# A change to a kernel

A Trainium2 kernel in raw Bass. Each change is traced through the code before it is run; then its result is given, and at the end why.

## The inputs

From the reference program:

~~~python
D_MODEL = 1024
BATCH = 1
SEQ = 2048
DEPTH = 1
MIX_WIDTH = D_MODEL
GROUP_WIDTH = MIX_WIDTH // 4
ATTN_HEADS = 4
ATTN_QK_DIM = GROUP_WIDTH // ATTN_HEADS // 2
ATTN_V_DIM = 2 * ATTN_QK_DIM
Q_BLOCK = 128
CONF_KERNEL = 31
SHORT_KERNEL = 3
POOL_WINDOWS = (2, 4, 8, 16)
POOL_GROUPS = len(POOL_WINDOWS)
POOL_GROUP_DIM = GROUP_WIDTH // POOL_GROUPS
D_FF = 4 * D_MODEL
EPS = 1e-6
N_MOD = 6
A_QK = ATTN_HEADS * 2 * ATTN_QK_DIM
A_V = ATTN_HEADS * ATTN_V_DIM
B_IN = 2 * GROUP_WIDTH
C_IN = 3 * GROUP_WIDTH
D_IN = GROUP_WIDTH
IN_WIDTH = 2 * A_QK + A_V + B_IN + C_IN + D_IN
IN_SPLITS = (A_QK, 2 * A_QK, 2 * A_QK + A_V, 2 * A_QK + A_V + B_IN, 2 * A_QK + A_V + B_IN + C_IN)
kernel_name = 'hybrid_parallel_headgroup_adaln_trunk'
_drawn_inputs = setup_inputs
def setup_inputs(seed: int = 0) -> dict:
    key = jax.random.key(seed)
    ks = jax.random.split(key, 24)
    f32 = jnp.float32
    nrm = lambda k, shape, sd: jax.random.normal(k, shape, f32) * sd
    L = DEPTH
    return {
        'x': nrm(ks[0], (BATCH, SEQ, D_MODEL), 1.0),
        'c': nrm(ks[1], (BATCH, D_MODEL), 1.0),
        'w_ada': nrm(ks[2], (L, D_MODEL, N_MOD * D_MODEL), D_MODEL ** -0.5),
        'b_ada': nrm(ks[3], (L, N_MOD * D_MODEL), 0.02),
        'norm1_g': 1.0 + nrm(ks[4], (L, D_MODEL), 0.02),
        'norm2_g': 1.0 + nrm(ks[5], (L, D_MODEL), 0.02),
        'w_in': nrm(ks[6], (L, D_MODEL, IN_WIDTH), D_MODEL ** -0.5),
        'w_out': nrm(ks[7], (L, MIX_WIDTH, D_MODEL), MIX_WIDTH ** -0.5),
        'q_norm_g': 1.0 + nrm(ks[8], (L, ATTN_QK_DIM), 0.02),
        'k_norm_g': 1.0 + nrm(ks[9], (L, ATTN_QK_DIM), 0.02),
        'lam_params': nrm(ks[10], (L, 4, ATTN_QK_DIM), 0.1),
        'attn_sub_g': 1.0 + nrm(ks[11], (L, ATTN_V_DIM), 0.02),
        'conf_dw_w': nrm(ks[12], (L, CONF_KERNEL, GROUP_WIDTH), CONF_KERNEL ** -0.5),
        'conf_dw_b': nrm(ks[13], (L, GROUP_WIDTH), 0.02),
        'conf_ln_g': 1.0 + nrm(ks[14], (L, GROUP_WIDTH), 0.02),
        'conf_ln_b': nrm(ks[15], (L, GROUP_WIDTH), 0.02),
        'short_conv_w': nrm(ks[16], (L, SHORT_KERNEL, GROUP_WIDTH), SHORT_KERNEL ** -0.5),
        'pool_w': nrm(ks[17], (L, POOL_GROUPS, POOL_GROUP_DIM, POOL_GROUP_DIM), POOL_GROUP_DIM ** -0.5),
        'pool_scale': 1.0 + nrm(ks[18], (L, GROUP_WIDTH), 0.1),
        'w_ff1': nrm(ks[19], (L, D_MODEL, D_FF), D_MODEL ** -0.5),
        'w_ff2': nrm(ks[20], (L, D_FF, D_MODEL), D_FF ** -0.5),
    }
def setup_inputs(seed=0):
    import zlib
    import numpy as np
    out = dict(_drawn_inputs(seed))
    spreads = {}
    factors = {'norm1_g': 3.268,
     'norm2_g': 14.17,
     'q_norm_g': 23.894,
     'k_norm_g': 22.683,
     'lam_params': 8.0,
     'attn_sub_g': 64.0,
     'conf_dw_b': 64.0,
     'conf_ln_g': 64.0,
     'conf_ln_b': 64.0,
     'pool_scale': 8.0}
    for name, (base, spread) in spreads.items():
        noise = np.random.default_rng([zlib.crc32(name.encode()), seed]).standard_normal(out[name].shape)
        drawn = base * np.exp(spread * noise) if base else spread * noise
        out[name] = __import__('jax').numpy.asarray(drawn.astype(out[name].dtype))
    for name, factor in factors.items():
        out[name] = (out[name] * factor).astype(out[name].dtype)
    return out
~~~

## The kernel

This version passes the check below. Parts that the changes do not touch are left out, as marked.

~~~python
from contextlib import ExitStack
import concourse.bass as bass
from concourse import mybir
F32 = mybir.dt.float32
F32R = mybir.dt.float32r
ALU = mybir.AluOpType
ACT = mybir.ActivationFunctionType
AX = mybir.AxisListType
P = 128
SEQ = 2048
D = 1024
DC = D // P
NT = SEQ // P
HALF = SEQ // 2
HT = HALF // P
BLK = 512
NB = HALF // BLK
GW = 256
GC = GW // P
D_FF = 4 * D
HEADS, QKD, VD = 4, 32, 64
MAPS = 2 * HEADS
SCALE = QKD ** -0.5
LAM_INIT = 0.2
EPS = 1e-6
TAPS = 31
STAPS = 3
POOL_HALO = 16
NEG = -1.0e30
Q0, K0, V0, VAL0, GATE0, BG0, CG0, XC0, UD0 = range(0, 9 * GW, GW)
ITEMS = [("q", Q0), ("k", K0), ("v", V0), ("gate", GATE0), ("val", VAL0), ("ud", UD0),
         ("cg", CG0), ("xc", XC0), ("bg", BG0)]
NI = len(ITEMS)
ITEM = DC * GW
KC_OUT = 4
FG = D_FF // GW
C_ITEMS = KC_OUT + 2 * FG
BROADCASTS = 10
# ... lines 39 to 44 left out
    def ln(h, b):
        return [("ln", h, b, s) for s in (0, 1)]
# ... lines 47 to 54 left out
UNITS = NT * HEADS
STEPS = UNITS + 7
def fills_of(u):
    out = [("stack", u // HEADS + 1, u % HEADS)] if u // HEADS + 1 < NT else []
    return out + [("att", j, f) for j in range(NT // 4) for f in range(GC) if u == 16 * j + 21 + f]
FILLS = [("stack", 0, f) for f in range(4)] + [x for u in range(STEPS) for x in fills_of(u)]
FILL_NO = {x: n for n, x in enumerate(FILLS)}
def fills_at(u):
    return [FILL_NO[x] for x in fills_of(u)]
def splits_at(u):
    return [(n, a) for n in range(1, NT) for a in range(2) if u == max(0, 4 * n - 6 + 2 * a)]
def sc_chunks(i):
    n = (i + 1) * P
    return [(c0, min(BLK, n - c0)) for c0 in range(0, n, BLK)]
def at_groups(u):
    n = u // HEADS + 1
    return [(k0, min(4, n - k0)) for k0 in range(0, n, 4)]
def running(counts):
    out = [0]
    for n in counts:
        out.append(out[-1] + n)
    return out
SC_NO = running(2 * len(sc_chunks(u // HEADS)) for u in range(UNITS))
AT_NO = running(len(at_groups(u)) for u in range(UNITS))
def trunk(nc, x, c, w_ada, b_ada, norm1_g, norm2_g, w_in, w_out, q_norm_g, k_norm_g, lam_params,
# ... lines 80 to 82 left out
    with ctx:
        KB = 1024
        base = 16512
        def sb(name, kb, shape, dt=F32):
            return nc.alloc_sbuf_tensor_at("sb_" + name, shape, dt, offset=base + int(kb * KB))
        def sem(name):
            return ctx.enter_context(nc.semaphore(name))
        qkv_d = nc.dram_tensor("qkv_scratch", (SEQ, 3 * GW), F32).ap()
        mix_d = nc.dram_tensor("mix_scratch", (D, SEQ), F32).ap()
        ident = sb("ident", 0, [P, P])
        ident_r = sb("ident_r", 0.5, [P, P], F32R)
        mask_r = sb("mask_r", 1, [P, P], F32R)
        ones_mean = sb("ones_mean", 1.5, [P, P])
# ... lines 96 to 140 left out
        table2 = sb("table2", 183.5, [R_END2, P])
        k_stack = sb("k_stack", 14, [P, MAPS, SEQ], F32R)
        scores = [sb(f"scores{s}", 94 + 16 * s, [P, 2, SEQ]) for s in range(3)]
        v_sb = sb("v_sb", 150, [P, NT, GW])
# ... lines 145 to 165 left out
        psum = ctx.enter_context(nc.psum_tensor("ps", [P, 8, BLK], F32))
        ps_t = psum[:, 0:2, :].rearrange("p a b -> p (a b)").rearrange("p (k t) -> p k t", t=P)
        tab_ld, bc_ld, dve_chain, act_chain, pool_chain = [sem(n) for n in (
            "tab_ld", "bc_ld", "dve_chain", "act_chain", "pool_chain")]
# ... lines 170 to 194 left out
        split_hi, split_lo, x_fill, x_read = [sem(n) for n in ("split_hi", "split_lo", "x_fill", "x_read")]
        sc_mm, sc_read, max_ready, exp_done, a_ready = [sem(n) for n in (
            "sc_mm", "sc_read", "max_ready", "exp_done", "a_ready")]
        at_mm, at_ready, pv_mm, pv_done, o_read = [sem(n) for n in (
            "at_mm", "at_ready", "pv_mm", "pv_done", "o_read")]
# ... lines 200 to 209 left out
        OUTS = projections()
        OUT_NO = {o: n for n, o in enumerate(OUTS)}
        def bank(o):
            return psum[:, (2, 3, 4, 7)[o % 4], :]
        def chan_no(h, cc, b):
            return (h * NB + b) * GC + cc
# ... lines 216 to 237 left out
        def used(w):
            h, i = divmod(w, NI)
            if i < 3:
                last = ("v", h, HT - 2, 0) if i == 2 else ("qk", h, HT - 1, 0)
            else:
                last = (ITEMS[i][0], h, GC - 1, NB - 1)
            return proj_ready, OUT_NO[last] + 1
        def qk_turn(n):
            return n // 2 * 3 + n % 2
        def v_turn(h, t):
            return (h * HT + t) // 2 * 3 + 2
        def slot_of_qk(n):
            return qk_turn(n) % 2
        def slot_of_v(h, t):
            return v_turn(h, t) % 2
        def stores_before_qk(n):
            return qk_turn(n) // 2
        def stores_before_v(h, t):
            return v_turn(h, t) // 2
        def stores_of_stage(n, short):
            return (2 * NB * GC * (n // (NB * GC)) + NB * GC * short + n % (NB * GC)) // 2
        def heads_tails(a):
            if a == 0:
                return q_split[:, :, 0:2, :], q_split[:, :, 2:4, :]
            return k_split[:, :, 0:4:2, :], k_split[:, :, 1:4:2, :]
        def mix_buf(n):
            return mix_early[n % 2] if n in (HT, HT + 1) else mix_in[n % 2]
        def wo_slot(hc, i):
            return i if hc else (i + 1) % 4
        def wo_raw(hc, i):
            return w_raw_x[i - 1] if hc == 0 and i in (1, 2) else w_raw
        def loaded(w):
            return w_ld, (w - 1) * 16
        def wo_loaded(hc, i):
            if hc == 0 and i < 3:
                return (wx_ld[i - 1], 16) if i else (w_ld, (2 * NI + 1) * 16)
            return loaded(2 * NI + hc * C_ITEMS + i)
        def by_k8(a):
            return a.rearrange("p (k n) -> p k n", k=DC)
        def by_k2(a):
            return a.rearrange("p (k n) -> p k n", k=2)
        def f32(ap):
            return ap.bitcast(F32)
        block = ctx.enter_context(nc.Block())
        @block.sync
        def _(sp):
            def rows(src):
                return src.rearrange("o (a p) -> (o a) p", p=P)
# ... lines 286 to 291 left out
            def load_small():
                sp.wait_ge(const_ready, 1)
                for g in range(4):
                    r = 64 * (g % 2)
                    sp.dma_start(pool_blk[r:r + 64, g // 2, r:r + 64], pool_w[0, g, :, :]).then_inc(bc_ld, 16)
                for dst, src in ((gain_qk[:, 0, :], q_norm_g[0, :]), (gain_qk[:, 1, :], k_norm_g[0, :]),
                                 (gain_sub[:, :], attn_sub_g[0, :]), (lam_in[:, :, :], lam_params[0, :, :]),
                                 (gate_row[:, 0, :], b_ada[0, 2 * D:3 * D]), (gate_row[:, 1, :], b_ada[0, 5 * D:6 * D])):
                    sp.dma_start(dst, src.partition_broadcast(P)).then_inc(bc_ld, 16)
            def raw_free(w):
                sp.wait_ge(whi_ready, w)
                sp.wait_ge(wlo_ready, w)
            def load_w_in(w):
                if w:
                    raw_free(w)
                c0 = ITEMS[w % NI][1]
                sp.dma_start(by_k8(w_raw[:, :]), w_in_v[:, :, c0:c0 + GW]).then_inc(w_ld, 16)
# ... lines 309 to 318 left out
            def load_x(n):
                if n >= 2:
                    sp.wait_ge(xt_ready, n - 1)
                sp.dma_start(x_in[n % 2][:, :], x_v[:, n, :]).then_inc(x_ld[n % 2], 16)
            def load_ada(h, k):
                if h * DC + k:
                    sp.wait_ge(ada_used, h * DC + k)
                gate0, norm0 = (2 + 3 * h) * D, (3 + h) * D
                sp.dma_start(ada[:, 0:D], w_ada_v[:, k, gate0:gate0 + D]).then_inc(ada_ld, 16)
                sp.dma_start(ada[:, D:2 * D], w_ada_v[:, k, norm0:norm0 + D]).then_inc(ada_ld, 16)
            def store_qk(n):
                sp.wait_ge(qk_ready, n + 1)
                s = slot_of_qk(n)
                sp.dma_start(qkv_v[:, n, 0:2 * GW], qkv_out[s][:, :]).then_inc(qkv_st[s], 16)
            def store_v(h, t):
                s = slot_of_v(h, t)
                sp.wait_ge(v_ready, h * HT // 2 + t // 2 + 1)
                sp.dma_start(qkv_v[:, h * HT + t:h * HT + t + 2, 2 * GW:3 * GW],
                             qkv_out[s][:, :].rearrange("p (t d) -> p t d", t=2)).then_inc(qkv_st[s], 16)
            def store_mixer(h, chunk, ready):
                for b in range(NB):
                    for cc in range(GC):
                        n = chan_no(h, cc, b)
                        t0 = h * HALF + b * BLK
                        sp.wait_ge(ready, n + 1)
                        sp.dma_start(mix_v[:, chunk + cc, t0:t0 + BLK], stage[n % 2][:, :]).then_inc(stage_st[n % 2], 16)
            def store_ln(h):
                sp.wait_ge(lnout_ready, GC * NB * (h + 1))
                sp.dma_start(mix_v[:, 2:4, h * HALF:(h + 1) * HALF], acc[:, :, :]).then_inc(ln_st, 16)
            def store_turn(n):
                store_qk(n)
                if n % 2:
                    store_v(n // HT, n % HT - 1)
# ... lines 352 to 395 left out
            def load_w_out(hc, i):
                w = 2 * NI + hc * C_ITEMS + i
                raw = wo_raw(hc, i)
                if raw is w_raw:
                    raw_free(w if hc or i == 0 else w - 2)
                sp.dma_start(by_k2(raw[:, :]), w_out_v[:, 2 * i:2 * i + 2, :]).then_inc(wo_loaded(hc, i)[0], 16)
            def load_mix(n):
                if n % HT >= 2:
                    sp.wait_ge(mix_ready, n - 1)
                sp.dma_start(mix_buf(n)[:, :, :], mix_v[:, :, n * P:(n + 1) * P]).then_inc(mix_ld[n % 2], 16)
# ... lines 406 to 414 left out
            def store_out(hc, t):
                sp.wait_ge(ff2_read, (hc + 1) * FG * 2 * HT - 2 * (HT - 1 - t))
                sp.dma_start(out_v[:, hc * HT + t, :], x_new[:, t, :]).then_inc(out_st, 16)
            def store_att(j):
                sp.wait_ge(x_read, FILL_NO["att", j, 1] + 1)
                sp.dma_start(mix_v[:, 0:2, j * BLK:(j + 1) * BLK], att_t[j % 2][:, :, :]).then_inc(attt_st[j % 2], 16)
            for j in range(NT // 4 - 1):
                store_att(j)
            for s in range(2):
                sp.wait_ge(attt_st[s], 16)
            sp.wait_ge(sc_mm, SC_NO[UNITS])
            for n in (0, 1):
                load_mix(n)
# ... lines 428 to 457 left out
                def load_ff(g):
                    w = 2 * g + (w0 + KC_OUT)
                    raw_free(w)
                    sp.dma_start(by_k8(w_raw[:, :]), w_ff1_v[:, :, bass.ds(g * GW, GW)]).then_inc(w_ld, 16)
                    raw_free(w + 1)
                    sp.dma_start(by_k2(w_raw[:, :]), w_ff2_v[:, bass.ds(g * 2, 2), :]).then_inc(w_ld, 16)
# ... lines 464 to 474 left out
            def link(ins):
                links[0] += 1
                ins.then_inc(pool_chain, 1)
                pool.wait_ge(pool_chain, links[0])
# ... lines 479 to 487 left out
            def norm_gain(n):
                pool.wait_ge(qn_ready, n + 1)
                v = qkv_out[slot_of_qk(n)][:, :].rearrange("p (a m d) -> p a m d", a=2, d=QKD)
                if n == 0:
                    pool.wait_ge(bc_ld, 16 * BROADCASTS)
                pool.tensor_tensor(out=v[:, 0], in0=v[:, 0], op=ALU.mult,
                                   in1=gain_qk[:, 0:1, :].to_broadcast([P, MAPS, QKD]))
                pool.tensor_tensor(out=v[:, 1], in0=v[:, 1], op=ALU.mult,
                                   in1=gain_qk[:, 1:2, :].to_broadcast([P, MAPS, QKD])).then_inc(qk_ready, 1)
# ... lines 497 to 509 left out
            def ln_out(h):
                for b in range(NB):
                    for cc in range(GC):
                        pool.wait_ge(lnsig_ready, chan_no(h, cc, b) + 1)
                        y = acc[:, cc, b * BLK:(b + 1) * BLK]
                        pool.tensor_tensor(out=y, in0=y, in1=ln_sig[h][:, :], op=ALU.mult).then_inc(lnout_ready, 1)
# ... lines 516 to 524 left out
            def split_tail(n, a):
                pool.wait_ge(split_hi, 2 * n + a + 1)
                hi, lo = heads_tails(a)
                src = qk_in[n % 2][:, a, :].rearrange("p (m o d) -> p m o d", o=1, d=QKD).to_broadcast([P, MAPS, 2, QKD])
                pool.tensor_tensor(out=lo, in0=src, in1=f32(hi), op=ALU.subtract).then_inc(split_lo, 1)
# ... lines 530 to 540 left out
        def _(act):
            A = nc.scalar.activation
            def w_head(w, s, ready, before, raw=w_raw):
                act.wait_ge(*ready)
                if before is not None:
                    act.wait_ge(*before)
                A(w_hi[s][:, :], raw[:, :], ACT.Copy).then_inc(whi_ready, 1)
            def w_in_head(w):
                w_head(w, w % 3, (w_ld, 16 * (w + 1)), used(w - 3) if w >= 3 else None)
            def rms_root(n):
                act.wait_ge(ms_ready, n + 1)
                A(stat[:, 4 * (n % 2) + 3:4 * (n % 2) + 4], stat[:, 4 * (n % 2) + 2:4 * (n % 2) + 3],
                  ACT.Sqrt, bias=eps_col).then_inc(rms_ready, 1)
            def modulate(n, tmp, gain, shift):
                act.wait_ge(xt_ready, n + 1)
                if n:
                    act.wait_ge(h_ready, n)
                for k in range(DC):
                    last = A(tmp[:, k, :], ps_t[:, k, :], ACT.Identity, scale=gain[:, k:k + 1], bias=shift[:, k:k + 1])
                last.then_inc(hmod_ready, 1)
            def h_head(n, tmp):
                act.wait_ge(hmod_ready, n + 1)
                t = n % HT
                A(h_hi[:, :, t * P:(t + 1) * P], tmp[:, :, :], ACT.Copy).then_inc(hhi_ready, 1)
            act.wait_ge(const_ready, 1)
            A(ident_r[:, :], ident[:, :], ACT.Copy)
            A(mask_r[:, :], h_tmp[:, 0, :], ACT.Copy).then_inc(act_chain, 1)
            act.wait_ge(tab_t, 1)
            A(col1[:, :], psum[:, 0, 0:R_END1], ACT.Copy).then_inc(tab_col, 1)
            A(col2[:, :], psum[:, 1, 0:R_END2], ACT.Copy).then_inc(tab_col, 1)
            act.wait_ge(tab_col, 2)
            A(silu_c[:, :], col1[:, R_C:R_B], ACT.Sigmoid).then_inc(sigc_ready, 1)
# ... lines 573 to 582 left out
            def qk_square(n):
                o = OUT_NO["qk", n // HT, n % HT, 0]
                act.wait_ge(proj_ready, o + 1)
                if n:
                    act.wait_ge(qss_ready, n)
                A(qk_sq[:, :], bank(o), ACT.Square).then_inc(qsq_ready, 1)
                act.wait_ge(qss_ready, n + 1)
                if n:
                    act.wait_ge(qn_ready, n)
                A(small[:, 48:64], small[:, 32:48], ACT.Sqrt, bias=eps_col, scale=1.0 / QKD).then_inc(qrms_ready, 1)
# ... lines 593 to 608 left out
            def each_block(kind, h, evacuate):
                for b in range(NB):
                    for cc in range(GC):
                        o = OUT_NO[kind, h, cc, b]
                        act.wait_ge(proj_ready, o + 1)
                        evacuate(o, cc, b, chan_no(h, cc, b))
            def to_ud(o, cc, b, n):
                if n >= GC:
                    act.wait_ge(halo_saved, n - GC + 1)
                A(ud[:, cc, POOL_HALO:], bank(o), ACT.Copy).then_inc(ud_ready, 1)
            def to_gated(func):
                def evacuate(o, cc, b, n):
                    A(gated[:, cc, b * BLK:(b + 1) * BLK], bank(o), func).then_inc(gated_ready, 1)
                return evacuate
            def to_pool_stage(o, cc, b, n):
                if n >= 2:
                    act.wait_ge(stage_st[n % 2], 16 * stores_of_stage(n, False))
                A(stage[n % 2][:, :], bank(o), ACT.Copy, scale=col1[:, R_PSC + cc:R_PSC + cc + 1]).then_inc(poolout_ready, 1)
            def copy_v(h, t):
                o, s = OUT_NO["v", h, t, 0], slot_of_v(h, t)
                act.wait_ge(proj_ready, o + 1)
                if stores_before_v(h, t):
                    act.wait_ge(qkv_st[s], 16 * stores_before_v(h, t))
                A(qkv_out[s][:, :], bank(o), ACT.Copy).then_inc(v_ready, 1)
# ... lines 633 to 676 left out
            def split_head(n, a):
                hi, lo = heads_tails(a)
                if a == 0:
                    act.wait_ge(qk_ld[n % 2], 16 * (n // 2 + 1))
                if n:
                    act.wait_ge(x_fill, FILL_NO["stack", n - 1, 2 * a + 1] + 1)
                src = qk_in[n % 2][:, a, :].rearrange("p (m o d) -> p m o d", o=1, d=QKD).to_broadcast([P, MAPS, 2, QKD])
                A(hi, src, ACT.Copy).then_inc(split_hi, 1)
            def read_fill(x):
                kind, i, f = FILLS[x]
                act.wait_ge(x_fill, x + 1)
                if kind == "stack":
                    m0, src = 4 * (f % 2), psum[:, 7, :].rearrange("p (m t) -> p m t", m=4)
                    dst = q_stack[i % 2][:, m0:m0 + 4, :] if f < 2 else k_stack[:, m0:m0 + 4, i * P:(i + 1) * P]
                else:
                    if i >= 2 and f == 0:
                        act.wait_ge(attt_st[i % 2], 16)
                    src, dst = psum[:, 7, :], att_t[i % 2][:, f, :]
                A(dst, src, ACT.Copy).then_inc(x_read, 1)
            def exps(u):
                i, s = u // HEADS, u % 3
                n = (i + 1) * P
                act.wait_ge(max_ready, u + 1)
                for m in range(2):
                    A(scores[s][:, m, 0:n], scores[s][:, m, 0:n], ACT.Exp, scale=SCALE, bias=bst[:, s, 10 + m:11 + m],
                      accum_out=bst[:, s, 12 + m:13 + m]).then_inc(exp_done, 1)
            def read_at(u, part):
                if not 0 <= u < UNITS:
                    return
                for g, (k0, nk) in list(enumerate(at_groups(u)))[part]:
                    gn = AT_NO[u] + g
                    act.wait_ge(at_mm, gn + 1)
                    if gn >= 2:
                        act.wait_ge(pv_mm, gn - 1)
                    A(a_t[gn % 2][:, 0:nk * P], psum[:, 4 + gn % 2, 0:nk * P], ACT.Copy).then_inc(at_ready, 1)
            def wo_head(hc, i, before):
                w_head(2 * NI + hc * C_ITEMS + i, wo_slot(hc, i), wo_loaded(hc, i), before, wo_raw(hc, i))
            def mix_head(n):
                act.wait_ge(mix_ld[n % 2], 16 * (n // 2 + 1))
                t = n % HT
                A(h_hi[:, :, t * P:(t + 1) * P], mix_buf(n)[:, :, :], ACT.Copy).then_inc(mixhi_ready, 1)
# ... lines 718 to 721 left out
            for u in range(STEPS):
# ... lines 723 to 734 left out
                if u == UNITS + 1:
                    act.wait_ge(sc_mm, SC_NO[UNITS])
                    mix_head(0)
                    mix_head(1)
                if u == UNITS + 4:
                    wo_head(0, 0, (at_mm, AT_NO[UNITS]))
            for hc in range(2):
# ... lines 742 to 764 left out
                def ff1_head(g, q, first=False):
                    w = 2 * g + (w0 + KC_OUT)
                    w_head(w, 2 * q, loaded(w),
                           all_w_out if first else (ff1_mm, 4 * g + (4 * FG * hc - 4)))
                def ff2_head(g, q, first=False):
                    w = 2 * g + (w0 + KC_OUT + 1)
                    w_head(w, 2 * q + 1, (w_folded, g + (hc * FG + 1)),
                           all_w_out if first else (ff2_mm, 16 * g + (16 * FG * hc - 16)))
                ff1_head(0, 0, True)
                modulate(NT + n0 + HT - 1, h_tmp2, gain2, shift2)
                h_head(NT + n0 + HT - 1, h_tmp2)
                ff2_head(0, 0, True)
                act.wait_ge(h_ready, NT + n0 + HT)
                def group(g, q, first=False, ahead=None):
                    if ahead is None:
                        ahead = (lambda: ff1_head(g + 1, 1 - q, first), lambda: ff2_head(g + 1, 1 - q, first))
                    def relu(f):
                        F = 4 * g + (4 * FG * hc + f)
                        act.wait_ge(ff1_mm, F + 1)
                        if not first:
                            act.wait_ge(u_ready, F - 3)
                        A(relu_t[f][:, :], psum[:, 2 + f % 2, :], ACT.Relu).then_inc(relu_ready, 1)
                    def u_head(f):
                        F = 4 * g + (4 * FG * hc + f)
                        b, j = f // 2, f % 2
                        act.wait_ge(sq_ready, F + 1)
                        if not first:
                            act.wait_ge(ff2_mm, 16 * g + (16 * FG * hc - 16 + 8 * b + 8))
                        A(u_hi[:, j, b * BLK:(b + 1) * BLK], relu_t[f][:, :], ACT.Copy).then_inc(uhi_ready, 1)
# ... lines 794 to 802 left out
                    u_head(3)
                group(0, 0, first=True)
                group(1, 1)
                with act.Fori(1, FG // 2 - 1) as it:
# ... lines 807 to 812 left out
        def _(dve):
            V = nc.vector
            links = [0]
            def mark(ins):
                links[0] += 1
                ins.then_inc(dve_chain, 1)
                return links[0]
            def link(ins):
                dve.wait_ge(dve_chain, mark(ins))
            def mean_square(n, src):
                s = 4 * (n % 2)
                V.bn_stats(bn[:, 0, :], src[:, 0:BLK])
                link(V.bn_stats(bn[:, 1, :], src[:, BLK:D]))
                link(V.bn_aggr(stat[:, s:s + 2], bn[:, :, :].rearrange("p a b -> p (a b)")))
                V.scalar_tensor_tensor(out=stat[:, s + 2:s + 3], in0=stat[:, s:s + 1], scalar=stat[:, s:s + 1],
                                       in1=stat[:, s + 1:s + 2], op0=ALU.mult, op1=ALU.add).then_inc(ms_ready, 1)
            def normalise(n, src, dst):
                s = 4 * (n % 2)
                dve.wait_ge(rms_ready, n + 1)
                link(V.reciprocal(stat[:, 8:9], stat[:, s + 3:s + 4]))
                V.tensor_scalar(dst, src, stat[:, 8:9], None, ALU.mult).then_inc(xn_ready, 1)
            def h_tail(n, tmp):
                t = n % HT
                dve.wait_ge(hhi_ready, n + 1)
                tok = slice(t * P, (t + 1) * P)
                V.tensor_tensor(out=h_lo[:, :, tok], in0=tmp[:, :, :], in1=f32(h_hi[:, :, tok]),
                                op=ALU.subtract).then_inc(h_ready, 1)
            def w_tail(w, s, raw=w_raw):
                dve.wait_ge(whi_ready, w + 1)
                V.tensor_tensor(out=w_lo[s][:, :], in0=raw[:, :], in1=f32(w_hi[s][:, :]),
                                op=ALU.subtract).then_inc(wlo_ready, 1)
            def w_in_tail(w):
                w_tail(w, w % 3)
            def w_fold(w):
                dve.wait_ge(*loaded(w))
                V.tensor_tensor(out=by_k2(w_raw[:, :]), in0=by_k2(w_raw[:, :]), op=ALU.mult,
                                in1=gate_row[:, 1:2, :].to_broadcast([P, 2, D])).then_inc(w_folded, 1)
            def columns(rows, n, tmp):
                blocks = tmp.rearrange("p (m c) -> p m c", c=P)
                link(V.tensor_tensor(out=blocks, in0=rows.rearrange("p a n -> p (a n)").rearrange("p (m c) -> p m c", c=P),
                                     in1=ident[:, :].rearrange("p (o c) -> p o c", o=1).to_broadcast([P, n, P]), op=ALU.mult))
                link(V.tensor_reduce(out=diag_sum[:, 0:n], in_=blocks, axis=AX.X, op=ALU.add))
# ... lines 855 to 878 left out
            dve.wait_ge(mod1_mm, 1)
            columns(psum[:, 2:6, :], 2 * DC, ada_first[0][:, :])
            V.tensor_tensor(out=shift1[:, :], in0=diag_sum[:, 0:DC], in1=col1[:, R_B:R_B + 8], op=ALU.add)
            link(V.tensor_tensor(out=gain1[:, :], in0=diag_sum[:, DC:2 * DC], in1=col1[:, R_B + 8:R_B + 16], op=ALU.add))
# ... lines 883 to 888 left out
            def qk_sums(n):
                dve.wait_ge(qsq_ready, n + 1)
                V.tensor_reduce(out=small[:, 32:48], in_=qk_sq[:, :].rearrange("p (a d) -> p a d", d=QKD),
                                axis=AX.X, op=ALU.add).then_inc(qss_ready, 1)
            def qk_normalise(n):
                s = slot_of_qk(n)
                dve.wait_ge(qrms_ready, n + 1)
                link(V.reciprocal(small[:, 64:80], small[:, 48:64]))
                if stores_before_qk(n):
                    dve.wait_ge(qkv_st[s], 16 * stores_before_qk(n))
                r = small[:, 64:80].rearrange("p (a o) -> p a o", o=1).to_broadcast([P, 2 * MAPS, QKD])
                V.tensor_tensor(out=qkv_out[s][:, :].rearrange("p (a d) -> p a d", d=QKD),
                                in0=bank(OUT_NO["qk", n // HT, n % HT, 0]).rearrange("p (a d) -> p a d", d=QKD),
                                in1=r, op=ALU.mult).then_inc(qn_ready, 1)
# ... lines 903 to 924 left out
            def pump(taps, n):
                for _ in range(n):
                    next(taps, None)
            def layer_norm(h, b):
                blk = slice(b * BLK, (b + 1) * BLK)
                o = OUT_NO["ln", h, b, 0]
                dve.wait_ge(proj_ready, o + 1)
                V.tensor_tensor(out=acc[:, 0, blk], in0=acc[:, 0, blk], in1=bank(o), op=ALU.subtract)
                V.tensor_tensor(out=acc[:, 1, blk], in0=acc[:, 1, blk], in1=bank(o), op=ALU.subtract).then_inc(lnd_ready, 1)
                dve.wait_ge(lnsd_ready, h * NB + b + 1)
                link(V.reciprocal(ln_rs[h][:, :], ln_rs[h][:, :]))
                V.tensor_tensor(out=acc[:, 0, blk], in0=acc[:, 0, blk], in1=ln_rs[h][:, :], op=ALU.mult)
                V.tensor_tensor(out=acc[:, 1, blk], in0=acc[:, 1, blk], in1=ln_rs[h][:, :], op=ALU.mult).then_inc(lnz_ready, 1)
# ... lines 938 to 954 left out
            def in_prod(h, cc, b):
                o = OUT_NO["xc", h, cc, b]
                dve.wait_ge(proj_ready, o + 1)
                dve.wait_ge(gated_ready, (2 * h + 1) * NB * GC + GC * b + cc + 1)
                V.tensor_tensor(out=prod[:, cc, STAPS - 1 + b * BLK:STAPS - 1 + (b + 1) * BLK], in0=bank(o),
                                in1=gated[:, cc, b * BLK:(b + 1) * BLK], op=ALU.mult).then_inc(prod_ready, 1)
            def short(h, cc, b):
                n = chan_no(h, cc, b)
                y = stage[n % 2][:, :]
                dve.wait_ge(stage_st[n % 2], 16 * stores_of_stage(n, True))
                for j in range(STAPS):
                    w = col2[:, R_SW + GC * j + cc:R_SW + GC * j + cc + 1]
# ... lines 967 to 974 left out
            def read_modulation(h):
                dve.wait_ge(ada_used, DC * (h + 1))
                V.tensor_tensor(out=gate_row[:, h, :], in0=gate_row[:, h, :],
                                in1=psum[:, 5:7, :].rearrange("p a n -> p (a n)"), op=ALU.add)
                columns(psum[:, 0:2, :], DC, h_tmp[:, :, :].rearrange("p k t -> p (k t)"))
                r = R_B + (3 + h) * DC
                if h == 0:
                    V.tensor_tensor(out=shift2[:, :], in0=diag_sum[:, 0:DC], in1=col1[:, r:r + DC], op=ALU.add).then_inc(mod2_ready, 1)
                else:
                    link(V.tensor_tensor(out=gain2[:, :], in0=diag_sum[:, 0:DC], in1=col1[:, r:r + DC], op=ALU.add))
                    V.scalar_tensor_tensor(out=gain2[:, :], in0=gain2[:, :], scalar=1.0, in1=col1[:, R_N2:R_DWB],
                                           op0=ALU.add, op1=ALU.mult).then_inc(mod2_ready, 1)
# ... lines 987 to 1058 left out
            def read_scores(u):
# ... lines 1060 to 1063 left out
                for m in range(2):
                    for ch, (c0, n) in enumerate(sc_chunks(i)):
                        r = SC_NO[u] + m * nch + ch
                        dve.wait_ge(sc_mm, r + 1)
                        V.tensor_scalar(scores[s][:, m, c0:c0 + n], psum[:, r % 4, 0:n], 1.0, None, ALU.mult, ALU.max,
                                        accum_out=bst[:, s, 4 * m + ch:4 * m + ch + 1]).then_inc(sc_read, 1)
                dve.wait_ge(sc_read, SC_NO[u + 1])
                link(V.tensor_reduce(out=bst[:, s, 8:10], axis=AX.X, op=ALU.max,
                                     in_=bst[:, s, 0:8].rearrange("p (m c) -> p m c", m=2)[:, :, 0:nch]))
                V.tensor_scalar(bst[:, s, 10:12], bst[:, s, 8:10], -SCALE, None, ALU.mult).then_inc(max_ready, 1)
            def combine(u):
                i, s = u // HEADS, u % 3
                n = (i + 1) * P
                dve.wait_ge(exp_done, 2 * (u + 1))
                link(V.reciprocal(bst[:, s, 14:16], bst[:, s, 12:14]))
                link(V.scalar_tensor_tensor(out=bst[:, s, 16:17], in0=bst[:, s, 12:13], scalar=bst[:, s, 15:16],
                                            in1=lam_neg, op0=ALU.mult, op1=ALU.mult))
                V.scalar_tensor_tensor(out=scores[s][:, 0, 0:n], in0=scores[s][:, 1, 0:n], scalar=bst[:, s, 16:17],
                                       in1=scores[s][:, 0, 0:n], op0=ALU.mult, op1=ALU.add).then_inc(a_ready, 1)
                link(V.tensor_copy(inv_s[:, u % 4:u % 4 + 1], bst[:, s, 14:15]))
            def read_o(u):
                i, hd = u // HEADS, u % HEADS
                dve.wait_ge(pv_mm, AT_NO[u + 1])
                V.tensor_scalar(att[:, i, hd * VD:(hd + 1) * VD], psum[:, 6, 0:VD],
                                inv_s[:, u % 4:u % 4 + 1], None, ALU.mult).then_inc(o_read, 1)
            def mix_tail(n):
                tok = slice(n % HT * P, (n % HT + 1) * P)
                dve.wait_ge(mixhi_ready, n + 1)
                V.tensor_tensor(out=h_lo[:, :, tok], in0=mix_buf(n)[:, :, :], in1=f32(h_hi[:, :, tok]),
                                op=ALU.subtract).then_inc(mix_ready, 1)
            def wo_tail(hc, i):
                w_tail(2 * NI + hc * C_ITEMS + i, wo_slot(hc, i), wo_raw(hc, i))
# ... lines 1096 to 1121 left out
            for hc in range(2):
# ... lines 1123 to 1127 left out
                for t in range(HT):
# ... lines 1129 to 1132 left out
                    for cb in range(2):
                        o, col = 2 * n + cb, slice(cb * BLK, (cb + 1) * BLK)
                        y = x_new[:, t, col]
                        dve.wait_ge(wo_mm, o + 1)
                        V.tensor_tensor(out=wo_gated[:, :], in0=psum[:, 4 + o % 4, :], in1=gate_row[:, 0, col],
                                        op=ALU.mult).then_inc(wo_read, 1)
                        dve.wait_ge(wo_read, o + 1)
# ... lines 1140 to 1146 left out
                def ff1_tail(g, q):
                    w_tail(2 * g + (w0 + KC_OUT), 2 * q)
                def ff2_fold(g):
                    w_fold(2 * g + (w0 + KC_OUT + 1))
                def ff2_tail(g, q):
                    w_tail(2 * g + (w0 + KC_OUT + 1), 2 * q + 1)
# ... lines 1153 to 1156 left out
                def group(g, q, last=False):
                    def square(f):
                        dve.wait_ge(relu_ready, 4 * g + (4 * FG * hc + f + 1))
                        V.tensor_tensor(out=relu_t[f][:, :], in0=relu_t[f][:, :], in1=relu_t[f][:, :],
                                        op=ALU.mult).then_inc(sq_ready, 1)
                    def u_tail(f):
                        b, j = f // 2, f % 2
                        blk = slice(b * BLK, (b + 1) * BLK)
                        dve.wait_ge(uhi_ready, 4 * g + (4 * FG * hc + f + 1))
                        V.tensor_tensor(out=u_lo[:, j, blk], in0=relu_t[f][:, :], in1=f32(u_hi[:, j, blk]),
                                        op=ALU.subtract).then_inc(u_ready, 1)
                    def accumulate(q0):
                        for o in range(q0, q0 + 8):
                            t, cb = o // 2, o % 2
                            y = x_new[:, t, cb * BLK:(cb + 1) * BLK]
                            dve.wait_ge(ff2_mm, 16 * g + (16 * FG * hc + o + 1))
                            V.tensor_tensor(out=y, in0=y, in1=psum[:, 4 + o % 4, :], op=ALU.add).then_inc(ff2_read, 1)
                    square(0)
                    if not last:
# ... lines 1176 to 1202 left out
                group(FG - 2, 0)
                group(FG - 1, 1, last=True)
        @block.tensor
        def _(pe):
            M = nc.tensor.matmul
            def mm3(dst, terms):
                last = len(terms) - 1
                for n, (ah, al, bh, bl) in enumerate(terms):
                    M(dst, ah, bh, start=(n == 0), stop=False)
                    M(dst, ah, bl, start=False, stop=False)
                    ins = M(dst, al, bh, start=False, stop=(n == last))
                return ins
            def transposes(n, src):
                pe.wait_ge(xn_ready, n + 1)
                if n:
                    pe.wait_ge(hmod_ready, n)
                for k in range(DC):
                    ins = nc.tensor.transpose(ps_t[:, k, :], src[:, k * P:(k + 1) * P], ident[:, :])
                ins.then_inc(xt_ready, 1)
            pe.wait_ge(const_ready, 1)
            pe.wait_ge(tab_ld, 16 * 10)
            nc.tensor.transpose(psum[:, 0, 0:R_END1], table1[:, :], ident[0:R_END1, 0:R_END1])
            nc.tensor.transpose(psum[:, 1, 0:R_END2], table2[:, :], ident[0:R_END2, 0:R_END2]).then_inc(tab_t, 1)
            pe.wait_ge(siluc_ready, 1)
            for k in range(DC):
                pe.wait_ge(ada0_ld[k % 4], 16 * (k // 4 + 1))
                for m in range(4):
                    ins = M(psum[:, 2 + m, :], silu_c[:, k:k + 1].to_broadcast([P, P]), ada_first[k % 4][:, m * BLK:(m + 1) * BLK],
                            start=(k == 0), stop=(k == DC - 1), skip_group_check=True)
                ins.then_inc(ada0_used if k < DC - 1 else mod1_mm, 1)
            pe.wait_ge(tab_col, 2)
            transposes(0, x_in[0])
            def free(o):
                if o >= 4:
                    pe.wait_ge(*released(o - 4))
            def item_ready(w):
                pe.wait_ge(wlo_ready, w + 1)
            def w8(w, part):
                return by_k8(part[w % 3][:, :])
            def project_rows(h, t, w, dst):
                tok = slice(t * P, (t + 1) * P)
                wh, wl = w8(w, w_hi), w8(w, w_lo)
                return mm3(dst, [(h_hi[:, k, tok], h_lo[:, k, tok], wh[:, k, :], wl[:, k, :]) for k in range(DC)])
            def project_cols(kind, h, w, middle=lambda: None):
                item_ready(w)
                wh, wl = w8(w, w_hi), w8(w, w_lo)
                for b in range(NB):
                    if b:
                        middle()
                    for cc in range(GC):
                        o = OUT_NO[kind, h, cc, b]
                        free(o)
                        col, tok = slice(cc * P, (cc + 1) * P), slice(b * BLK, (b + 1) * BLK)
                        ins = mm3(bank(o), [(wh[:, k, col], wl[:, k, col], h_hi[:, k, tok], h_lo[:, k, tok])
                                            for k in range(DC)])
                        ins.then_inc(proj_ready, 1)
            def modulation(h, k):
                pe.wait_ge(ada_ld, 32 * (h * DC + k + 1))
                if h and k == 0:
                    pe.wait_ge(mod2_ready, 1)
                for n, to in enumerate((5, 6, 0, 1)):
                    ins = M(psum[:, to, :], silu_c[:, k:k + 1].to_broadcast([P, P]), ada[:, n * BLK:(n + 1) * BLK],
                            start=(k == 0), stop=(k == DC - 1), skip_group_check=True)
                ins.then_inc(ada_used, 1)
            def layer_norm(h, b):
                pe.wait_ge(conv_ready, h * NB + b + 1)
                for s in (0, 1):
                    o = OUT_NO["ln", h, b, s]
                    free(o)
                    if s:
                        pe.wait_ge(lnsq_ready, h * NB + b + 1)
                    for cc in range(GC):
                        src = ln_sq[h][:, cc, :] if s else acc[:, cc, b * BLK:(b + 1) * BLK]
                        ins = M(bank(o), ones_mean[:, :], src, start=(cc == 0), stop=(cc == GC - 1))
                    ins.then_inc(proj_ready, 1)
            def project_v(h, t):
                o = OUT_NO["v", h, t // 2 * 2, 0]
                if t % 2 == 0:
                    free(o)
                return project_rows(h, t, h * NI + 2, bank(o)[:, t % 2 * GW:(t % 2 + 1) * GW])
            def next_tile():
                pe.wait_ge(mod2_ready, 1)
                transposes(HT, x_in[HT % 2])
            for h in range(2):
                w0 = h * NI
                for t in range(HT):
                    n = h * HT + t
                    if t + 1 < HT:
                        transposes(n + 1, x_in[(n + 1) % 2])
                    o = OUT_NO["qk", h, t, 0]
                    pe.wait_ge(h_ready, n + 1)
                    free(o)
                    item_ready(w0)
                    project_rows(h, t, w0, bank(o)[:, 0:GW])
                    item_ready(w0 + 1)
                    project_rows(h, t, w0 + 1, bank(o)[:, GW:2 * GW]).then_inc(proj_ready, 1)
                    if t == 1:
                        item_ready(w0 + 2)
                        project_v(h, 0)
                    if t:
                        ins = project_v(h, t)
                        if t % 2:
                            ins.then_inc(proj_ready, 1)
                modulation(h, 0)
                if h:
                    layer_norm(0, 0)
                project_cols("gate", h, w0 + 3, lambda: modulation(h, 1))
                modulation(h, 2)
                if h:
                    layer_norm(0, 1)
                project_cols("val", h, w0 + 4)
                modulation(h, 3)
                project_cols("ud", h, w0 + 5)
                modulation(h, 4)
                project_cols("cg", h, w0 + 6)
                modulation(h, 5)
                for b in range(NB):
                    for cc in range(GC):
                        o = OUT_NO["pool", h, cc, b]
                        free(o)
                        pe.wait_ge(pool_y, chan_no(h, cc, b) + 1)
                        if h == 0 and b == 0 and cc == 0:
                            pe.wait_ge(bc_ld, 16 * BROADCASTS)
                        M(bank(o), pool_blk[:, cc, :], pool_in[:, cc, b * BLK:(b + 1) * BLK],
                          start=True, stop=True).then_inc(proj_ready, 1)
                project_cols("xc", h, w0 + 7, lambda: modulation(h, 6))
                modulation(h, 7)
                if h:
                    layer_norm(1, 0)
                project_cols("bg", h, w0 + 8, (lambda: None) if h else next_tile)
            layer_norm(1, 1)
            for o in range(len(OUTS) - 4, len(OUTS)):
                pe.wait_ge(*released(o))
            pe.wait_ge(mod2_ready, 2)
            pe.wait_ge(hmod_ready, NT)
            def fill(x):
                kind, i, f = FILLS[x]
                if x:
                    pe.wait_ge(x_read, x)
                if kind == "stack":
                    a = f // 2
                    pe.wait_ge(split_lo, 2 * i + a + 1)
                    src = f32((k_split if a else q_split)[:, :, :, :]).rearrange("p m s d -> p m (s d)")
                    srcs = [src[:, 4 * (f % 2) + m, :] for m in range(4)]
                else:
                    pe.wait_ge(att_ready, i + 1)
                    srcs = [att[:, 4 * i + t, f * P:(f + 1) * P] for t in range(4)]
                for m, s in enumerate(srcs):
                    ins = nc.tensor.transpose(psum[:, 7, m * P:(m + 1) * P], s, ident[:, :])
                ins.then_inc(x_fill, 1)
            def score(u, between):
                i, hd = u // HEADS, u % HEADS
                if hd == 0:
                    pe.wait_ge(x_read, FILL_NO["stack", i, 3] + 1)
                r = SC_NO[u]
                for m in range(2):
                    for c0, n in sc_chunks(i):
                        if r >= 4:
                            pe.wait_ge(sc_read, r - 3)
                        diag = c0 + n == (i + 1) * P
                        ins = M(psum[:, r % 4, 0:n], q_stack[i % 2][:, 2 * hd + m, :], k_stack[:, 2 * hd + m, c0:c0 + n],
                                start=True, stop=not diag, skip_group_check=diag)
                        if diag:
                            ins = M(psum[:, r % 4, n - P:n], ident_r[:, :], mask_r[:, :], start=False, stop=True,
                                    skip_group_check=True)
                        ins.then_inc(sc_mm, 1)
                        r += 1
            def attend(u):
                if not 0 <= u < UNITS:
                    return
                i, hd = u // HEADS, u % HEADS
                s = u % 3
                pe.wait_ge(a_ready, u + 1)
                groups = at_groups(u)
                if u == 0:
                    pe.wait_ge(v_ld, 16)
                def turn(g):
                    gn, (k0, nk) = AT_NO[u] + g, groups[g]
                    if gn >= 2:
                        pe.wait_ge(at_ready, gn - 1)
                    for k in range(nk):
                        ins = nc.tensor.transpose(psum[:, 4 + gn % 2, k * P:(k + 1) * P],
                                                  scores[s][:, 0, (k0 + k) * P:(k0 + k + 1) * P], ident[:, :])
                    ins.then_inc(at_mm, 1)
                def product(g):
                    gn, (k0, nk) = AT_NO[u] + g, groups[g]
                    pe.wait_ge(at_ready, gn + 1)
                    if g == 0 and u:
                        pe.wait_ge(o_read, u)
                    for k in range(nk):
                        ins = M(psum[:, 6, 0:VD], a_t[gn % 2][:, k * P:(k + 1) * P],
                                v_sb[:, k0 + k, hd * VD:(hd + 1) * VD], start=(k0 + k == 0), stop=(k0 + k == i))
                    ins.then_inc(pv_mm, 1)
                last = len(groups) - 1
                turn(0)
                if last:
                    turn(1)
                yield
                for g in range(last + 1):
                    product(g)
                    if g + 2 <= last:
                        turn(g + 2)
                    yield
            for x in range(4):
                fill(x)
            for u in range(STEPS):
                for x in fills_at(u):
                    fill(x)
                pieces = attend(u - 2)
                next(pieces, None)
                if u < UNITS:
                    score(u, pieces)
                for _ in pieces:
                    pass
            pe.wait_ge(x_read, len(FILLS))
            pe.wait_ge(o_read, UNITS)
            pe.wait_ge(sc_read, SC_NO[UNITS])
            pe.wait_ge(at_ready, AT_NO[UNITS])
            for hc in range(2):
                w0 = 2 * NI + hc * C_ITEMS
                n0 = hc * HT
                for t in range(HT):
                    n, tok = n0 + t, slice(t * P, (t + 1) * P)
                    pe.wait_ge(mix_ready, n + 1)
                    for cb in range(2):
                        o, col = 2 * n + cb, slice(cb * BLK, (cb + 1) * BLK)
                        if t >= 2:
                            pe.wait_ge(wo_read, o - 3)
                        elif hc:
                            pe.wait_ge(ff2_read, FG * 2 * HT - 3 + 2 * t + cb)
                        for i in range(KC_OUT):
                            if t == 0 and cb == 0:
                                item_ready(w0 + i)
                            slot = wo_slot(hc, i)
                            for kk in range(2):
                                k = 2 * i + kk
                                wh, wl = by_k2(w_hi[slot][:, :])[:, kk, col], by_k2(w_lo[slot][:, :])[:, kk, col]
                                M(psum[:, 4 + o % 4, :], h_hi[:, k, tok], wh, start=(k == 0), stop=False)
                                M(psum[:, 4 + o % 4, :], h_hi[:, k, tok], wl, start=False, stop=False)
                                ins = M(psum[:, 4 + o % 4, :], h_lo[:, k, tok], wh, start=False, stop=(k == DC - 1))
                        ins.then_inc(wo_mm, 1)
                    if t:
                        transposes(NT + n - 1, xn2)
                def group(g, q, first=False):
                    w = 2 * g + (w0 + KC_OUT)
                    s1, s2 = 2 * q, 2 * q + 1
                    pe.wait_ge(wlo_ready, w + 1)
                    for b in range(NB):
                        if first and b:
                            transposes(NT + n0 + HT - 1, xn2)
                        for j in range(2):
                            f = 2 * b + j
                            if not (first and b == 0):
                                pe.wait_ge(relu_ready, 4 * g + (4 * FG * hc + f - 1))
                            if first:
                                pe.wait_ge(h_ready, NT + n0 + 4 * (b + 1))
                            col, tok = slice(j * P, (j + 1) * P), slice(b * BLK, (b + 1) * BLK)
                            wh, wl = by_k8(w_hi[s1][:, :]), by_k8(w_lo[s1][:, :])
                            ins = mm3(psum[:, 2 + f % 2, :], [(wh[:, k, col], wl[:, k, col], h_hi[:, k, tok], h_lo[:, k, tok])
                                                              for k in range(DC)])
                            ins.then_inc(ff1_mm, 1)
                    pe.wait_ge(wlo_ready, w + 2)
                    wh, wl = by_k2(w_hi[s2][:, :]), by_k2(w_lo[s2][:, :])
                    for o in range(2 * HT):
                        t, cb = o // 2, o % 2
                        tok, col = slice(t * P, (t + 1) * P), slice(cb * BLK, (cb + 1) * BLK)
                        if o % 8 == 0:
                            pe.wait_ge(u_ready, 4 * g + (4 * FG * hc + o // 4 + 2))
                        if first and o < 4:
                            pe.wait_ge(wo_read, 2 * (n0 + HT) - 3 + o)
                        else:
                            pe.wait_ge(ff2_read, 16 * g + (16 * FG * hc + o - 3))
                        ins = mm3(psum[:, 4 + o % 4, :], [(u_hi[:, j, tok], u_lo[:, j, tok], wh[:, j, col], wl[:, j, col])
                                                          for j in range(2)])
                        ins.then_inc(ff2_mm, 1)
                group(0, 0, first=True)
                group(1, 1)
                with pe.Fori(1, FG // 2) as it:
                    for q in range(2):
                        group(it * 2 + q, q)
INPUTS = ["x", "c", "w_ada", "b_ada", "norm1_g", "norm2_g", "w_in", "w_out", "q_norm_g", "k_norm_g",
          "lam_params", "attn_sub_g", "conf_dw_w", "conf_dw_b", "conf_ln_g", "conf_ln_b", "short_conv_w",
          "pool_w", "pool_scale", "w_ff1", "w_ff2"]
def kernel(**inputs):
    import numpy as np
    import concourse.bacc as bacc
    from concourse.bass_utils import run_bass_kernel_spmd
    nc = bacc.Bacc("TRN2", target_bir_lowering=False, num_devices=1)
    arrays, args = {}, []
    for name in INPUTS:
        a = np.ascontiguousarray(inputs[name])
        arrays["in_" + name] = a
        args.append(nc.dram_tensor("in_" + name, a.shape, mybir.dt.from_np(a.dtype), kind="ExternalInput").ap())
    out = nc.dram_tensor("out", (1, SEQ, D), F32, kind="ExternalOutput").ap()
    trunk(nc, *args, out)
    r = run_bass_kernel_spmd(nc, [arrays], core_ids=[0])
    return r.results[0]["out"]
~~~

## The check

Each version is built for the chip and then run in the instruction-level simulator with its race detector on. The run must end, and the outputs must be finite and agree with the reference within bounds. A version can fail by a data race, a semaphore race, a deadlock, NaN or inf, wrong values, a read of memory that it has not written, or a refusal by the build. The simulator fills memory that was never written with NaN and refuses most reads of bytes that still belong to an earlier tile.

## Change 1, to the kernel above

~~~diff
--- before.py
+++ after.py
@@ -1410,6 +1410,10 @@
                     fill(x)
                 pieces = attend(u - 2)
                 next(pieces, None)
+                if u in (8, 30):
+                    pe.wait_ge(sc_read, SC_NO[u])
+                    for q in range(40):
+                        M(psum[:, SC_NO[u] % 4, 0:BLK], ident_r[:, :], k_stack[:, 0, 0:BLK], start=True, stop=True)
                 if u < UNITS:
                     score(u, pieces)
                 for _ in pieces:
~~~

### Trace

1. There is one hunk, in the PE step loop between `next(pieces, None)` and `score(u, pieces)`. For u = 8 and u = 30 it adds a wait on `sc_read` and 40 matmuls into PSUM bank `SC_NO[u] % 4`, all 512 columns. The operands are `ident_r` and `k_stack[:, 0, 0:512]`. No increment is added.

2. Numbers. Tiles i = 0..3 have one chunk per map, so two scores a unit: `SC_NO[8]` = 16, bank 0. Units 0..15 give 32. Units 16..29 have two chunks per map, giving 56 more: `SC_NO[30]` = 88, bank 0. The output is 512 fp32, exactly one 2 KiB bank.

3. Operand legality: `ident_r` is F32R [128,128] and the moving operand is F32R [128,512]. The mask matmul uses the same stationary tile and `score` the same moving tensor. Both lie in SBUF and the output in PSUM. Legal.

4. Is bank 0 still being read by DVE? `read_scores` reads `psum[:, r % 4, 0:n]` and increments `sc_read` in r order on one engine. At u = 8 the wait for 16 covers r = 0..15, bank 0's last reader being r = 12. At u = 30 the wait for 88 covers r = 84. No DVE read of bank 0 is left. ACT reads banks 4, 5 and 7 here, and `read_o` reads bank 6. No collision.

5. Can DVE start on bank 0 during the 40 matmuls? The next reader, r = 16, needs `sc_mm` 17, which only `score(8)` raises. The Trainium skill's TensorE page says that matmuls start and complete in program order, so that increment follows the added writes. The same holds for r = 88 and `sc_mm` 89.

6. Does junk stay in the result? Score r = 16 has n = 384 with `start=True`, which clears the written bits of the bank and overwrites columns 0:384; the mask then adds only at 256:384. DVE reads 0:384. Columns 384:512 keep the added product, unread until i = 3 writes all 512 with start. Score r = 88 is 512 wide with start. Nothing survives, and no group is open in bank 0, since every earlier score ended with stop.

7. Are the `k_stack` bytes ready? At u = 8, `fill(12)`, which is ("stack", 3, 0), comes first and waits `x_read` 12, so stack 2's fills 8..11 have been copied by ACT. Columns 0:384 are current. At u = 30 tiles 0..3 are long since written.

8. Columns 384:512 at u = 8: they belong to tile 3, whose fill for maps 0..3 is ("stack", 3, 2), at u = 10. So that part is read before `k_stack` is written there. Is it never-written memory? `k_stack` starts at 14 KB and spans 64 KB; the allocations of the first phase are left out. `h_hi` and `h_lo` are 32 KB each by their indexing, and ACT waits for `sc_mm` at `SC_NO[UNITS]` before `mix_head(0)` writes `h_hi`, which fits `h_hi` and `h_lo` lying under `k_stack`. If so, the bytes are finite F32R values from token tile 3 of the second half, which PE already waited for through `h_ready`. The offset itself is unseen. The product lands only in unread columns by step 6.

9. Does the later write of those columns race with the added read? ACT writes them after `x_fill` reaches 15, raised by PE transposes issued after the 40 matmuls. In-order completion closes it.

10. Does the new wait deadlock? At u = 30, the original `score(30)` waits `sc_read` 88 for r = 91, before any product of `attend(28)`, because `score` never advances `between`. So the DVE order already delivers it at that point. At u = 8 the wait for 16 needs `read_scores(7)`, with `sc_mm` 16 already issued; the old code asked only 14 there. The DVE step loop is left out, but the u = 30 case shows that reads of unit u-1 do not need products of unit u-2. Slot 7 % 3 = 1 was last used by unit 4, whose `attend` has been fully issued. No cycle is visible.

11. Semaphore races: `sc_read` has one incrementing engine and is never cleared here. A further waiter on a monotone count changes nothing.

12. Weighing: the riskiest access is the early read of `k_stack` columns 384:512 at u = 8. It is harmless if older finite data lies there, which the ACT wait before `mix_head(0)` supports, and its result is overwritten or unread. Bank 0 is closed by `pe.wait_ge(sc_read, SC_NO[u])`. The forecast is a pass with extra PE time.

Verdict before the run: it passes the check (chance of passing: 86 in 100).

### Result

The version read memory that it had not written, or went out of bounds.

~~~text
RuntimeError: Attempt to read data for sbuf tensor sb_k_stack_112 (id: 69) accessed memory that's potentially conflicting with
  - sb_h_hi_71 (line 87, 
~~~

## Trying a fix

The message, cut after "line 87,", says that a read of `sb_k_stack_112` met bytes that still belong to `sb_h_hi_71`. Step 8 named the access and called it harmless. At u = 8 the added matmul reads `k_stack[:, 0, 0:BLK]`, columns 0:512. `fill(12)` has waited for `x_read` 12, so tiles 0..2 are stored, which is 3 × 128 = 384 columns. Tile 3's fill for map 0, ("stack", 3, 2), comes at u = 10, so 384:512 still belongs to `h_hi`. Unread products do not excuse the operand read. A repair can confine the read to stored columns. Waiting for tile 3 there would deadlock, since its fill is issued later. The same line at u = 30 reads tiles 0..3, all stored.

~~~diff
--- before.py
+++ after.py
@@ -1413,6 +1413,7 @@
                 if u in (8, 30):
                     pe.wait_ge(sc_read, SC_NO[u])
+                    n = sc_chunks(u // HEADS)[0][1]
                     for q in range(40):
-                        M(psum[:, SC_NO[u] % 4, 0:BLK], ident_r[:, :], k_stack[:, 0, 0:BLK], start=True, stop=True)
+                        M(psum[:, SC_NO[u] % 4, 0:n], ident_r[:, :], k_stack[:, 0, 0:n], start=True, stop=True)
                 if u < UNITS:
                     score(u, pieces)
~~~

The first chunk is 384 wide at u = 8 and 512 at u = 30, the same columns that `score(u)` reads next, and the earlier `x_read` wait covers them. All 80 matmuls stay, though 40 are narrower. Bank 0 is still guarded by `sc_read` and overwritten by the score's start. What remains is the left-out DVE order behind the wait for 16; the wait for 88 already existed at u = 30, so a deadlock is unlikely. Chance of passing: 93 in 100.

The patched version passed the check.

The pass bears out u = 8 as the place: the patched width differs from `BLK` only there, since n is 384 at u = 8 and 512 at u = 30. The patch removes the refused read and adds no order. It gives up a quarter of the width of 40 matmuls. Both bursts ran together with their waits, so neither is proven alone, and the patched version was not run on a chip.

## Why change 1 failed

The rule comes from the check's text: most reads of bytes that still belong to an earlier tensor are refused, and the message shows this one among them. It applies to the operand as it is read, whatever becomes of the product.

Before the change, `sc_chunks(i)` protected these lines: the moving operand of `score(u, pieces)` ends with tile i, whose copy the `x_read` wait at `hd == 0` covers. The added matmul took the constant `BLK` in place of that width.

On a chip the stale values would feed only bank 0. `score(8)` overwrites columns 0:384 with `start=True`, and columns 384:512 go unread until a full-width start. By the PSUM page's start rule and the code, only the checker objects; no chip run was made.

The trace in hindsight. Step 8 reached the exact place, then asked only whether the memory was "never-written" and closed on "If so, the bytes are finite F32R values". The check refuses this matmul's read of another tensor's bytes whether or not they are finite, so the overlap that step 8 used as reassurance was itself the failure. Step 12 repeated the error by calling the read harmless.

The printed order of `fills_of` against the width `0:BLK` was enough to show that `k_stack` had no writer yet for those columns. Any older content would then be foreign, and empty memory would be refused as unwritten.

Step 8's "token tile 3 of the second half" also assumed that the two tensors start at the same offset, which neither the code printed nor the message shows. The counts 16 and 88, the bank numbers and the wait arithmetic in steps 2, 4, 7 and 10 hold. The patched version keeps those waits and passed.

To carry over. When an added read takes a fixed width of a buffer that fills tile by tile over reused memory, compare that width with the columns written by that step. Under this checker a discarded result does not excuse reading another tensor's bytes.
